# A change to a kernel

A Trainium2 kernel in Tile. Each change is traced through the code before it is run; then its result is given, and at the end why.

## The inputs

From the reference program:

~~~python
D_MODEL = 1024
BATCH = 1
SEQ = 256
DEPTH = 2
HEAD_DIM = 64
BLOCK = 128
A_GROUPS = ((128, 1), (512, 4), (2048, 16))
A_HEADS = 12
A_W = A_HEADS * HEAD_DIM
B_Q_HEADS = 16
B_KV_HEADS = 2
B_WINDOW = 128
B_QW = B_Q_HEADS * HEAD_DIM
B_KVW = B_KV_HEADS * HEAD_DIM
C_HEADS = 8
C_KEY_DIM = 64
C_VAL_DIM = 128
C_CHUNK = 128
C_QK = C_HEADS * C_KEY_DIM
C_V = C_HEADS * C_VAL_DIM
N_BRANCH = 3
D_FF = 2816
ROPE_THETA = 10000.0
LN_EPS = 1e-5
ALPHA = (2.0 * DEPTH) ** 0.25
BETA = (8.0 * DEPTH) ** -0.25
IN_SPLITS = (A_W, A_W, A_W, A_W, A_W, A_W, A_W, A_W, A_W, B_QW, B_KVW, B_KVW, C_QK, C_QK, C_V, C_V, N_BRANCH * D_MODEL)
V_COLS = (2, 5, 8, 11, 14)
IN_COLS = sum(IN_SPLITS)
kernel_name = 'hybrid_dilated_swa_retention_macaron_deepnorm'
_drawn_inputs = setup_inputs
def setup_inputs(seed: int = 0) -> dict:
    key = jax.random.key(seed)
    ks = jax.random.split(key, 20)
    f32 = jnp.float32
    def nrm(k, shape, scale):
        return jax.random.normal(k, shape, f32) * scale
    x = jax.random.normal(ks[0], (BATCH, SEQ, D_MODEL), f32)
    offsets = jax.random.randint(ks[1], (BATCH, 1), 0, 4096, dtype=jnp.int32)
    positions = (jnp.arange(SEQ, dtype=jnp.int32)[None, :] + offsets).astype(jnp.int32)
    col_scale = jnp.concatenate([jnp.full((n,), BETA if i in V_COLS else 1.0, f32) for i, n in enumerate(IN_SPLITS)])
    w_in = nrm(ks[2], (DEPTH, D_MODEL, IN_COLS), D_MODEL ** -0.5) * col_scale
    gate_bias = nrm(ks[3], (DEPTH, N_BRANCH * D_MODEL), 0.02)
    attn_sinks = nrm(ks[4], (DEPTH, B_Q_HEADS), 0.5)
    w_proj_a = nrm(ks[5], (DEPTH, A_W, D_MODEL), BETA * A_W ** -0.5)
    w_proj_b = nrm(ks[6], (DEPTH, B_QW, D_MODEL), BETA * B_QW ** -0.5)
    w_proj_c = nrm(ks[7], (DEPTH, C_V, D_MODEL), BETA * C_V ** -0.5)
    w_out = nrm(ks[8], (DEPTH, D_MODEL, D_MODEL), BETA * D_MODEL ** -0.5)
    ffn1_up = nrm(ks[9], (DEPTH, D_MODEL, 2 * D_FF), D_MODEL ** -0.5)
    ffn1_down = nrm(ks[10], (DEPTH, D_FF, D_MODEL), BETA * D_FF ** -0.5)
    ffn2_up = nrm(ks[11], (DEPTH, D_MODEL, 2 * D_FF), D_MODEL ** -0.5)
    ffn2_down = nrm(ks[12], (DEPTH, D_FF, D_MODEL), BETA * D_FF ** -0.5)
    ln1_g = 1.0 + nrm(ks[13], (DEPTH, D_MODEL), 0.02)
    ln1_b = nrm(ks[14], (DEPTH, D_MODEL), 0.02)
    ln2_g = 1.0 + nrm(ks[15], (DEPTH, D_MODEL), 0.02)
    ln2_b = nrm(ks[16], (DEPTH, D_MODEL), 0.02)
    ln3_g = 1.0 + nrm(ks[17], (DEPTH, D_MODEL), 0.02)
    ln3_b = nrm(ks[18], (DEPTH, D_MODEL), 0.02)
    return {'x': x, 'positions': positions, 'w_in': w_in, 'gate_bias': gate_bias, 'attn_sinks': attn_sinks,
            'w_proj_a': w_proj_a, 'w_proj_b': w_proj_b, 'w_proj_c': w_proj_c, 'w_out': w_out,
            'ffn1_up': ffn1_up, 'ffn1_down': ffn1_down, 'ffn2_up': ffn2_up, 'ffn2_down': ffn2_down,
            'ln1_g': ln1_g, 'ln1_b': ln1_b, 'ln2_g': ln2_g, 'ln2_b': ln2_b, 'ln3_g': ln3_g, 'ln3_b': ln3_b}
def setup_inputs(seed=0):
    import zlib
    import numpy as np
    out = dict(_drawn_inputs(seed))
    spreads = {}
    factors = {'gate_bias': 64.0, 'attn_sinks': 25.19, 'w_proj_a': 4.295, 'w_proj_b': 4.003}
    for name, (base, spread) in spreads.items():
        noise = np.random.default_rng([zlib.crc32(name.encode()), seed]).standard_normal(out[name].shape)
        drawn = base * np.exp(spread * noise) if base else spread * noise
        out[name] = __import__('jax').numpy.asarray(drawn.astype(out[name].dtype))
    for name, factor in factors.items():
        out[name] = (out[name] * factor).astype(out[name].dtype)
    return out
~~~

## The kernel

This version passes the check below. Parts that the changes do not touch are left out, as marked.

~~~python
import math
from collections import deque
from contextlib import ExitStack
import numpy as np
import concourse.bass as bass
import concourse.tile as tile
from concourse import mybir
F32 = mybir.dt.float32
F32R = mybir.dt.float32r
I32 = mybir.dt.int32
AF = mybir.ActivationFunctionType
OP = mybir.AluOpType
PS = bass.MemoryType.PSUM
S, D, DEPTH, DFF = 256, 1024, 2, 2816
NA, HB, HC = 12, 16, 8
ALPHA = float(np.float32((2.0 * DEPTH) ** 0.25))
EPS = float(np.float32(1e-5))
NEG = -1e30
AW = 768
OFF_QB = 9 * AW
OFF_KB = OFF_QB + 1024
OFF_CQ = OFF_KB + 256
OFF_CK = OFF_CQ + 512
OFF_CV = OFF_CK + 512
OFF_CG = OFF_CV + 1024
OFF_G = OFF_CG + 1024
PI_ORDER = np.concatenate([np.arange(0, S, 2), np.arange(1, S, 2)])
def up_cols(j):
    return np.concatenate([np.arange(256 * j, 256 * j + 256), DFF + np.arange(256 * j, 256 * j + 256)])
def a_cols(part, s):
    return part * AW + 256 * s + np.arange(256)
def mixer_chunks():
    out = []
    for n in range(2):
        out.append(("bq", n, OFF_QB + 512 * n + np.arange(512)))
    out.append(("bkv", 0, np.concatenate([OFF_KB + np.arange(256), a_cols(8, 0)])))
    for s in range(3):
        for g in range(3):
            out.append(("aqk", (s, g), np.concatenate([a_cols(3 * g, s), a_cols(3 * g + 1, s)])))
        out.append(("av12", s, np.concatenate([a_cols(2, s), a_cols(5, s)])))
        if s == 1:
            out.append(("av3", 1, np.concatenate([a_cols(8, 1), a_cols(8, 2)])))
    out.append(("cq", 0, OFF_CQ + np.arange(512)))
    out.append(("ck", 0, OFF_CK + np.arange(512)))
    for n in range(2):
        out.append(("cg", n, OFF_CG + 512 * n + np.arange(512)))
    for n in range(2):
        out.append(("cv", n, OFF_CV + 512 * n + np.arange(512)))
    return out
def k_groups(kt):
    r = kt % 4
    return ([(0, r)] if r else []) + [(k, 4) for k in range(r, kt, 4)]
def plan():
    out = []
    std = lambda n: 512 * n + np.arange(512)
    def ffn(w):
        for j in range(11):
            out.append((w + "_up", "up", j, up_cols(j), 8))
        for n in range(2):
            out.append((w + "_down", "down", n, std(n), 22))
    ffn("ffn1")
    for kind, arg, cols in mixer_chunks():
        out.append(("w_in", kind, arg, cols, 8))
    for b, (w, kt) in enumerate((("w_proj_a", 6), ("w_proj_b", 8), ("w_proj_c", 8))):
        for n in range(2):
            out.append(("w_in", "gate", (b, n), OFF_G + 1024 * b + std(n), 8))
        for n in range(2):
            out.append((w, "proj", (b, n), std(n), kt))
    for n in range(2):
        out.append(("w_out", "out", n, std(n), 8))
    ffn("ffn2")
    return out
def unit_order():
    p = plan()
    units, outs = [], []
    for c, (_, kind, _, _, kt) in enumerate(p):
        if kind == "out":
            outs.append(c)
            if len(outs) == 2:
                units += [(c2, k, n) for k, n in k_groups(8) for c2 in outs]
        else:
            units += [(c, k, n) for k, n in k_groups(kt)]
    return p, units
def masks():
    pos = PI_ORDER
# ... lines 86 to 99 left out
def decay():
    f = np.float32
    h = np.arange(HC, dtype=f)
    lg = np.log1p(-np.exp2(f(-5.0) - h))
    i = np.arange(256, dtype=f)
    rel = i[None, :] - np.arange(128, dtype=f)[:, None]
    t = np.exp(lg[:, None, None] * np.maximum(rel, f(0.0)))
    t = np.where(rel >= 0, t, f(0.0)) * f(0.125)
    return np.ascontiguousarray(t.transpose(1, 0, 2)).astype(f)
class Kernel:
    PREP = 3
    STAGE = 3
    def __init__(self, ctx, tc, a):
        self.tc, self.nc, self.a = tc, tc.nc, a
        self.ctx = ctx
        pool = lambda n, **k: ctx.enter_context(tc.tile_pool(name=n, **k))
        self.per = pool("per", bufs=1)
        self.wst = pool("wst", bufs=self.STAGE)
        self.whl = pool("whl", bufs=4)
        self.sml = pool("sml", bufs=4)
        self.acc = pool("acc", bufs=4, space=PS)
        self.pt = pool("pt", bufs=2, space=PS)
        self.p1 = pool("p1", bufs=1, space=PS)
        self.tasks, self.fresh = [[], []], []
        self.waiting = deque()
        self.fast = False
        self.now = 0
    def start(self, gen):
        self.fresh.append(gen)
    def queue(self, gen):
        self.waiting.append((self.now + 2, gen))
    def tick(self, half):
        alive = []
        for g in self.tasks[half]:
            try:
                next(g)
                alive.append(g)
            except StopIteration:
                pass
        if self.waiting and self.waiting[0][0] <= self.now and (half == 1 or self.fast):
            g = self.waiting.popleft()[1]
            next(g)
            alive.append(g)
        self.tasks[half] = alive + self.fresh
        self.fresh = []
        self.now += 1
    def busy(self):
        return self.waiting or self.fresh or self.tasks[0] or self.tasks[1]
    def drain(self):
        while self.busy():
            self.tick(0)
            self.tick(1)
# ... lines 152 to 163 left out
        for c, k, n, _ in self.units:
# ... lines 165 to 169 left out
    def dma_until(self, u):
        while self.dma_next <= min(u, len(self.units) - 1):
            _, _, n, off = self.units[self.dma_next]
            t = self.wst.tile([128, 4, 512], F32, name="ws")
            w = self.a["w"]
            src = bass.AP(tensor=w.tensor, offset=w.offset + off, ap=[[n * 512, 128], [1, n * 512]])
            if self.dma_next:
                self.nc.sync.dma_start(t[:, :n].rearrange("p k n -> p (k n)"), src)
            else:
                for k in range(n):
                    src = bass.AP(tensor=w.tensor, offset=w.offset + off + 512 * k, ap=[[n * 512, 128], [1, 512]])
                    self.nc.sync.dma_start(t[:, k], src)
            self.staged[self.dma_next] = t
            self.dma_next += 1
    def hi_until(self, u):
        while self.hi_next <= min(u, len(self.units) - 1):
            v = self.hi_next
            n = self.units[v][2]
            self.dma_until(v)
            wh = self.whl.tile([128, 4, 512], F32R, name="wh")
            wl = self.whl.tile([128, 4, 512], F32R, name="wl")
            self.ready[v] = (wh, wl)
            if v:
                self.nc.scalar.activation(wh[:, :n], self.staged[v][:, :n], AF.Copy)
            self.hi_next += 1
    def lo_until(self, u):
        self.hi_until(u)
        while self.lo_next <= min(u, len(self.units) - 1):
            v = self.lo_next
            n = self.units[v][2]
            ws = self.staged.pop(v)
            wh, wl = self.ready[v]
            if v:
                self.nc.vector.tensor_tensor(wl[:, :n], ws[:, :n], wh[:, :n].bitcast(F32), op=OP.subtract)
            else:
                for k in range(n):
                    self.split(wh[:, k], wl[:, k], ws[:, k])
            self.lo_next += 1
            self.dma_until(v + self.STAGE)
    def mm_unit(self, u, t):
        nc = self.nc
        c, k0, n, _ = self.units[u]
        ch = self.chunks[c]
        self.fast = ch["kind"] in ("cq", "ck", "cg", "cv") or len(self.waiting) > 0 and self.waiting[0][1].__name__ == "b_item"
        if ch["ps"][t] is None:
            ch["ps"][t] = self.acc.tile([128, 512], F32, name="acc")
        ps = ch["ps"][t]
        wh, wl = self.ready[u]
        if ch["kind"] == "gate" and ch["arg"][1] == 0 and k0 == 0 and t == 0:
            self.drain()
            self.queue_yT(ch["arg"][0], 6 if ch["arg"][0] == 0 else 8)
        ch["left"][t] -= 1
        parts = self.lhs(ch, t)
        for c0, c1, f in parts:
            for k in range(n):
                h, l = f(k0 + k)
                first = k0 + k == 0 and c0 == 0
                last = ch["left"][t] == 0 and k == n - 1
                kw = dict(skip_group_check=len(parts) > 1)
                nc.tensor.matmul(ps[:, c0:c1], l, wh[:, k, c0:c1], start=first, stop=False, **kw)
                nc.tensor.matmul(ps[:, c0:c1], h, wl[:, k, c0:c1], start=False, stop=False, **kw)
                nc.tensor.matmul(ps[:, c0:c1], h, wh[:, k, c0:c1], start=False, stop=last, **kw)
        if ch["left"][t] == 0:
            getattr(self, "done_" + ch["kind"])(ch, t, ps)
            ch["ps"][t] = None
    def lhs(self, ch, t):
        kind = ch["kind"]
        def nat(hi, lo):
            return lambda k: (hi(k)[:, 128 * t:128 * t + 128], lo(k)[:, 128 * t:128 * t + 128])
        def perm(v):
            return v.rearrange("p (a c) -> p c a", c=2)[:, t]
# ... lines 241 to 248 left out
        else:
            f = nat(lambda k: self.xT[0][:, k, :], lambda k: self.xT[1][:, k, :])
            p = lambda k: (perm(self.xT[0][:, k, :]), perm(self.xT[1][:, k, :]))
            if kind in ("aqk", "av12", "av3"):
                f = p
            elif kind == "bkv":
                return [(0, 256, f), (256, 512, p)]
        return [(0, 512, f)]
    def setup(self):
        nc, a = self.nc, self.a
        self.x = [self.per.tile([128, 1024], F32, name=f"x{t}") for t in range(2)]
        for t in range(2):
            nc.scalar.dma_start(self.x[t], a["x"][128 * t:128 * t + 128])
        self.dma_until(self.STAGE - 1)
        self.ident = self.per.tile([128, 128], F32, name="ident")
        nc.scalar.dma_start(self.ident, a["ident"])
        self.xT = [self.per.tile([128, 8, 256], F32R, name=f"xT{i}") for i in range(2)]
        self.mask = self.per.tile([128, 1280], F32, name="mask")
        self.g = self.per.tile([128, 1024], F32, name="gain")
        self.b = self.per.tile([128, 1024], F32, name="bias")
        self.sink = self.per.tile([128, DEPTH, HB], F32, name="sink")
        self.nhalf = self.per.tile([128, 4], F32, name="nhalf")
        nc.vector.memset(self.nhalf, -0.5)
        self.cos = self.per.tile([128, 4, 32], F32, name="cos")
        self.sin = self.per.tile([128, 4, 64], F32, name="sin")
        self.st = [self.per.tile([128, 2, 6], F32, name=f"st{t}") for t in range(2)]
    def late_setup(self):
        nc, a = self.nc, self.a
        nc.scalar.dma_start(self.mask, a["mask"])
        sk = a["attn_sinks"]
        nc.scalar.dma_start(self.sink, bass.AP(tensor=sk.tensor, offset=sk.offset, ap=[[0, 128], [HB, DEPTH], [1, HB]]))
        with ExitStack() as c:
            p = c.enter_context(self.tc.tile_pool(name="trig", bufs=1))
            pos = p.tile([128, 4], I32, name="pos")
            nc.scalar.dma_start(pos, a["pos"])
            inv = p.tile([128, 32], F32, name="inv")
            iv = a["inv"]
            nc.scalar.dma_start(inv, bass.AP(tensor=iv.tensor, offset=iv.offset, ap=[[0, 128], [1, 32]]))
            pf = p.tile([128, 4], F32, name="pf")
            nc.vector.tensor_copy(pf, pos)
            ang = p.tile([128, 4, 32], F32, name="ang")
            for j in range(4):
                nc.vector.tensor_scalar(ang[:, j], inv, pf[:, j:j + 1], None, op0=OP.mult)
            n = p.tile([128, 4, 32], F32, name="n")
            nc.vector.tensor_scalar(n, ang, float(1.0 / (2.0 * math.pi)), None, op0=OP.mult)
            nc.vector.tensor_scalar(n, n, 12582912.0, None, op0=OP.add)
            nc.vector.tensor_scalar(n, n, 12582912.0, None, op0=OP.subtract)
            rest = 2.0 * math.pi
            for bits in (7, 7, 7, 24):
                e = math.floor(math.log2(rest))
                q = 2.0 ** (e - bits + 1)
                part = round(rest / q) * q if bits == 24 else math.floor(rest / q) * q
                rest -= part
                nc.vector.scalar_tensor_tensor(ang, n, -float(part), ang, op0=OP.mult, op1=OP.add)
            lim = 3.1415925
            nc.vector.tensor_scalar(ang, ang, lim, -lim, op0=OP.min, op1=OP.max)
            nc.scalar.activation(self.sin[:, :, 32:64], ang, AF.Sin)
            neg = p.tile([128, 4, 32], F32, name="neg")
            nc.vector.tensor_scalar(neg, ang, -1.0, None, op0=OP.mult)
            nc.vector.tensor_tensor(ang, ang, neg, op=OP.max)
            nc.vector.tensor_scalar(ang, ang, -1.0, math.pi / 2.0, op0=OP.mult, op1=OP.add)
            nc.scalar.activation(self.cos, ang, AF.Sin)
            nc.vector.tensor_scalar(self.sin[:, :, 0:32], self.sin[:, :, 32:64], -1.0, None, op0=OP.mult)
    def load_gain(self, which, l):
        nc = self.nc
        for t, n in ((self.g, "g"), (self.b, "b")):
            v = self.a[f"ln{which}_{n}"]
            nc.sync.dma_start(t, bass.AP(tensor=v.tensor, offset=v.offset + l * D, ap=[[0, 128], [1, D]]))
    def split(self, hi, lo, ps):
        self.nc.scalar.activation(hi, ps, AF.Copy)
        self.nc.vector.tensor_tensor(lo, ps, hi.bitcast(F32), op=OP.subtract)
    def x_transposes(self, t):
        nc = self.nc
        for j in range(2):
            ps = self.pt.tile([128, 4, 128], F32, name="T")
            for k in range(4):
                c = 512 * j + 128 * k
                nc.tensor.transpose(ps[:, k], self.x[t][:, c:c + 128], self.ident)
            sl = lambda v: v[:, 4 * j:4 * j + 4, 128 * t:128 * t + 128]
            self.split(sl(self.xT[0]), sl(self.xT[1]), ps)
    def residual(self, t, n, ps, scale):
        nc = self.nc
        xs = self.x[t][:, 512 * n:512 * n + 512]
        nc.vector.scalar_tensor_tensor(xs, xs, scale, ps, op0=OP.mult, op1=OP.add)
        nc.vector.bn_stats(self.st[t][:, n], xs)
    def norm(self, t, eps):
        nc = self.nc
        mv = self.sml.tile([128, 2], F32, name="mv")
        nc.vector.bn_aggr(mv, self.st[t])
        rs = self.sml.tile([128, 1], F32, name="rs")
# ... lines 339 to 345 left out
    def done_up(self, ch, t, ps):
        nc, j = self.nc, ch["arg"]
        sa = self.fp.tile([128, 256], F32, name="sa", bufs=2)
        nc.scalar.activation(sa, ps[:, :256], AF.Silu)
        if t == 0:
            self.h = self.fp.tile([128, 2, 256], F32, name="h", bufs=2)
        nc.vector.tensor_tensor(self.h[:, t], sa, ps[:, 256:], op=OP.mult)
        if t == 1:
            self.start(self.h_transposes(j, self.h))
    def h_transposes(self, j, h):
        nc = self.nc
        ps = self.pt.tile([128, 2, 256], F32, name="T")
        for b in range(2):
            for t in range(2):
                nc.tensor.transpose(ps[:, b, 128 * t:128 * t + 128], h[:, t, 128 * b:128 * b + 128], self.ident)
        self.split(self.hT[0][:, 2 * j:2 * j + 2], self.hT[1][:, 2 * j:2 * j + 2], ps)
        yield
    def done_down(self, ch, t, ps):
        n = ch["arg"]
        self.residual(t, n, ps, 2.0 * ALPHA)
        if n == 1:
            self.norm(t, 4.0 * EPS)
    def rope(self, dst, ps, trig, heads):
        nc = self.nc
        cos, sin = self.cos[:, trig], self.sin[:, trig]
        w = 64 * heads
        t1 = self.mp.tile([128, 512], F32, name="rt", bufs=2)
        t2 = self.mp.tile([128, 512], F32, name="rt", bufs=2)
        v = lambda x: x.rearrange("p (h d) -> p h d", d=64)
        hv = lambda x, i: v(x)[:, :, 32 * i:32 * i + 32]
        u = lambda x: x.rearrange("p (h d) -> p h d", d=32)
        nc.vector.tensor_tensor(u(t1[:, :w]), u(ps), cos[:, None, :].to_broadcast([128, 2 * heads, 32]), op=OP.mult)
        for i in range(2):
            nc.vector.tensor_tensor(hv(t2[:, :w], i), hv(ps, 1 - i),
                                    sin[:, None, 32 * i:32 * i + 32].to_broadcast([128, heads, 32]), op=OP.mult)
        nc.vector.tensor_tensor(dst, t1[:, :w], t2[:, :w], op=OP.add)
    def qk_task(self, ro, slab, t, srcs):
        nc = self.nc
        ps = self.pt.tile([128, 4, 128], F32, name="T")
        for i, c in enumerate(srcs):
            nc.tensor.transpose(ps[:, i], c, self.ident)
        nc.scalar.activation(slab[:, :len(srcs), 128 * t:128 * t + 128], ps[:, :len(srcs)], AF.Copy)
        yield
    def roped(self, ch, t, ps, trig, slab):
        ro = self.mp.tile([128, 512], F32, name="ro", bufs=2)
        self.rope(ro, ps, trig, 8)
        self.start(self.qk_task(ro, slab, t, [ro[:, 128 * b:128 * b + 128] for b in range(4)]))
    def new_slab(self):
        return self.mp.tile([128, 4, 256], F32, name="slab", bufs=6)
    def done_aqk(self, ch, t, ps):
        s, g = ch["arg"]
        if t == 0:
            self.aqk[s, g] = self.new_slab()
        self.roped(ch, t, ps, 2 + t, self.aqk[s, g])
    def va(self, s):
        if s not in self.av:
            self.av[s] = self.mp.tile([128, 3, 2, 256], F32, name="va", bufs=2)
        return self.av[s]
    def done_av12(self, ch, t, ps):
        s = ch["arg"]
        self.nc.scalar.activation(self.va(s)[:, 0:2, t], ps.rearrange("p (g c) -> p g c", g=2), AF.Copy)
        if t == 1 and s != 1:
            self.queue_a(s)
    def done_av3(self, ch, t, ps):
        for s in (1, 2):
            self.nc.scalar.activation(self.va(s)[:, 2, t], ps[:, 256 * s - 256:256 * s], AF.Copy)
        if t == 1:
            self.queue_a(1)
    def done_bkv(self, ch, t, ps):
        nc = self.nc
        nc.scalar.activation(self.va(0)[:, 2, t], ps[:, 256:], AF.Copy)
        if t == 0:
            self.kb = self.mp.tile([128, 2, 256], F32, name="kb", bufs=1)
            self.vb = self.mp.tile([128, 2, 128], F32, name="vb", bufs=1)
        nc.scalar.activation(self.vb[:, t], ps[:, 128:256], AF.Copy)
        ro = self.mp.tile([128, 512], F32, name="ro", bufs=2)
        self.rope(ro[:, :128], ps[:, :128], t, 2)
        nc.vector.tensor_copy(ro[:, 128:384].rearrange("p (g r d) -> p g r d", g=2, r=2),
                              ro[:, :128].rearrange("p (g d) -> p g d", g=2)[:, :, None, :].to_broadcast([128, 2, 2, 64]))
        self.start(self.qk_task(ro, self.kb, t, [ro[:, 128:256], ro[:, 256:384]]))
        if t == 1:
            for n in range(2):
                for h in range(8):
                    self.queue(self.b_item(n, h))
    def queue_a(self, s):
        for h in range(4):
            for t in range(2):
                self.queue(self.a_item(s, h, t))
    def at(self):
        return self.mp.tile([128, 512], F32, name="at", bufs=4)
    def transpose_p(self, P, n):
        nc = self.nc
        ps = self.pt.tile([128, 512], F32, name="T")
        for i in range(n):
            nc.tensor.transpose(ps[:, 128 * i:128 * i + 128], P[:, 128 * i:128 * i + 128], self.ident)
        T = self.at()
        nc.scalar.activation(T[:, :128 * n], ps[:, :128 * n], AF.Copy)
        return T
    def a_item(self, s, h, t):
        nc = self.nc
        if h == 0 and t == 0:
            self.a_den[s] = self.sml.tile([128, 2, 4], F32, name="aden", bufs=2)
            if s == 0:
                self.y[0] = self.mp.tile([128, 2, 1024], F32, name="y", bufs=3)
        den = self.a_den[s]
        r = slice(64 * (h % 2), 64 * (h % 2) + 64)
        b = h // 2
        tq = slice(128 * t, 128 * t + 128)
        Sp = self.p1.tile([128, 512], F32, name="S")
        for g in range(3):
            k = self.aqk[s, g]
            dst, keys = ((slice(0, 256), slice(0, 256)), (slice(256, 384), tq), (slice(384, 512), tq))[g]
            nc.tensor.matmul(Sp[:, dst], k[r, b, tq], k[r, 2 + b, keys], start=True, stop=True)
        P = self.at()
        mx = self.sml.tile([128, 1], F32, name="mx")
        nc.vector.tensor_tensor_reduce(out=P, in0=Sp, in1=self.mask[:, 512 * t:512 * t + 512], op0=OP.add, op1=OP.max,
                                       scale=1.0, scalar=-3e38, accum_out=mx)
        nc.vector.tensor_scalar(mx, mx, -0.125, None, op0=OP.mult)
        nc.scalar.activation(P, P, AF.Exp, bias=mx, scale=0.125, accum_out=den[:, t, h:h + 1])
        yield
        T = self.transpose_p(P, 4)
        yield
        if h == 0 and t == 0:
            self.a_u[s] = self.p1.tile([128, 2, 4, 64], F32, name="U")
        U = self.a_u[s]
        v = self.av[s][:, :, :, 64 * h:64 * h + 64]
        for i, (g, kt) in enumerate(((0, 0), (0, 1), (1, t), (2, t))):
            nc.tensor.matmul(U[:, t, h], T[:, 128 * i:128 * i + 128], v[:, g, kt], start=i == 0, stop=i == 3)
        if h == 3 and t == 1:
            rd = self.sml.tile([128, 2, 4], F32, name="ard", bufs=2)
            nc.vector.reciprocal(rd, den)
            for tt in range(2):
                nc.vector.tensor_tensor(self.y[0][:, tt, 256 * s:256 * s + 256].rearrange("p (h d) -> p h d", d=64),
                                        U[:, tt], rd[:, tt, :, None].to_broadcast([128, 4, 64]), op=OP.mult)
        yield
    def done_bq(self, ch, t, ps):
        n = ch["arg"]
        if t == 0:
            self.bq[n] = self.new_slab()
        self.roped(ch, t, ps, t, self.bq[n])
    def b_item(self, n, h):
        nc, l = self.nc, self.layer
        q = h // 4
        if h == 0 and n == 0:
            self.y[1] = self.mp.tile([128, 2, 1024], F32, name="y", bufs=3)
        if h % 4 == 0:
            self.b_den[n, q] = self.sml.tile([128, 2, 4], F32, name="bden", bufs=2)
            self.b_es[n, q] = self.sml.tile([128, 2, 4], F32, name="bes", bufs=2)
        den, es = self.b_den[n, q], self.b_es[n, q]
        r = slice(64 * (h % 2), 64 * (h % 2) + 64)
        Q, K = self.bq[n][r, h // 2], self.kb[r, n]
        Sp = self.p1.tile([128, 512], F32, name="S")
        nc.tensor.matmul(Sp[:, 0:128], Q[:, 0:128], K[:, 0:128], start=True, stop=True)
        nc.tensor.matmul(Sp[:, 128:384], Q[:, 128:256], K, start=True, stop=True)
        P = self.at()
        mx = self.sml.tile([128, 2], F32, name="bmx")
        cols = (slice(0, 128), slice(128, 384))
        mask = (self.mask[:, 1152:1280], self.mask[:, 1024:1280])
        for t in range(2):
            nc.vector.tensor_tensor_reduce(out=P[:, cols[t]], in0=Sp[:, cols[t]],
                                           in1=mask[t], op0=OP.add, op1=OP.max, scale=1.0, scalar=-3e38, accum_out=mx[:, t:t + 1])
        sk = self.sink[:, l, 8 * n + h:8 * n + h + 1]
        nc.vector.tensor_scalar(mx, mx, 0.125, sk, op0=OP.mult, op1=OP.max)
        nm = self.sml.tile([128, 2], F32, name="bnm")
        nc.vector.tensor_scalar(nm, mx, -1.0, None, op0=OP.mult)
        for t in range(2):
            nc.scalar.activation(P[:, cols[t]], P[:, cols[t]], AF.Exp, bias=nm[:, t:t + 1], scale=0.125,
                                 accum_out=den[:, t, h % 4:h % 4 + 1])
        nc.scalar.activation(es[:, :, h % 4], mx, AF.Exp, bias=sk, scale=-1.0)
        yield
        T = self.transpose_p(P, 3)
        yield
        if h % 4 == 0:
            self.b_u[n, q] = self.p1.tile([128, 2, 4, 64], F32, name="U")
        U = self.b_u[n, q]
        v = self.vb[:, :, 64 * n:64 * n + 64]
        nc.tensor.matmul(U[:, 0, h % 4], T[:, 0:128], v[:, 0], start=True, stop=True)
        nc.tensor.matmul(U[:, 1, h % 4], T[:, 128:256], v[:, 0], start=True, stop=False)
        nc.tensor.matmul(U[:, 1, h % 4], T[:, 256:384], v[:, 1], start=False, stop=True)
        if h % 4 == 3:
            nc.vector.tensor_tensor(den, den, es, op=OP.add)
            rd = self.sml.tile([128, 2, 4], F32, name="brd", bufs=2)
            nc.vector.reciprocal(rd, den)
            for t in range(2):
                c0 = 512 * n + 256 * q
                nc.vector.tensor_tensor(self.y[1][:, t, c0:c0 + 256].rearrange("p (h d) -> p h d", d=64),
                                        U[:, t], rd[:, t, :, None].to_broadcast([128, 4, 64]), op=OP.mult)
        yield
    def done_cq(self, ch, t, ps):
        if t == 0:
            self.cqk = [self.new_slab(), None]
        self.roped(ch, t, ps, t, self.cqk[0])
    def done_ck(self, ch, t, ps):
        if t == 0:
            self.cqk[1] = self.new_slab()
        self.roped(ch, t, ps, t, self.cqk[1])
        if t == 1:
            self.dec = []
            for i in range(2):
                d = self.new_slab()
                self.nc.gpsimd.dma_start(d, self.a["decay"][:, 4 * i:4 * i + 4])
                self.dec.append(d)
    def done_cg(self, ch, t, ps):
        n = ch["arg"]
        if n == 0 and t == 0:
            self.y[2] = self.mp.tile([128, 2, 1024], F32, name="y", bufs=3)
        self.nc.scalar.activation(self.y[2][:, t, 512 * n:512 * n + 512], ps, AF.Silu)
    def done_cv(self, ch, t, ps):
        n = ch["arg"]
        if t == 0:
            self.cv[n] = self.mp.tile([128, 2, 512], F32, name="va", bufs=2)
        self.nc.scalar.activation(self.cv[n][:, t], ps, AF.Copy)
        if t == 1:
            for h in range(4):
                self.queue(self.c_item(4 * n + h))
    def c_item(self, h):
        nc = self.nc
        r = slice(64 * (h % 2), 64 * (h % 2) + 64)
        Q, K = self.cqk[0][r, h // 2], self.cqk[1][r, h // 2]
        Sp = self.p1.tile([128, 512], F32, name="S")
        nc.tensor.matmul(Sp[:, 0:256], K[:, 0:128], Q, start=True, stop=True)
        nc.tensor.matmul(Sp[:, 256:384], K[:, 128:256], Q[:, 128:256], start=True, stop=True)
        A = self.at()
        dec = self.dec[h // 4][:, h % 4]
        nc.vector.tensor_tensor(A[:, 0:256], Sp[:, 0:256], dec, op=OP.mult)
        nc.vector.tensor_tensor(A[:, 256:384], Sp[:, 256:384], dec[:, 0:128], op=OP.mult)
        yield
        if h % 2 == 0:
            self.c_u = self.p1.tile([128, 2, 2, 128], F32, name="U")
        U = self.c_u
        v = self.cv[h // 4][:, :, 128 * (h % 4):128 * (h % 4) + 128]
        nc.tensor.matmul(U[:, 0, h % 2], A[:, 0:128], v[:, 0], start=True, stop=True)
        nc.tensor.matmul(U[:, 1, h % 2], A[:, 128:256], v[:, 0], start=True, stop=False)
        nc.tensor.matmul(U[:, 1, h % 2], A[:, 256:384], v[:, 1], start=False, stop=True)
        if h % 2 == 1:
            st = self.sml.tile([128, 4, 6], F32, name="cst", bufs=2)
            mv = self.sml.tile([128, 4, 2], F32, name="cmv", bufs=2)
            for i in range(4):
                nc.vector.bn_stats(st[:, i], U[:, i // 2, i % 2])
                nc.vector.bn_aggr(mv[:, i], st[:, i:i + 1])
            rs = self.sml.tile([128, 4], F32, name="crs", bufs=2)
            nc.vector.tensor_scalar(rs, mv[:, :, 1], EPS, None, op0=OP.add)
            nc.gpsimd.tensor_tensor(rs, rs, self.nhalf, op=OP.pow)
            z = self.y[2].rearrange("p t (h d) -> p t h d", d=128)[:, :, h - 1:h + 1]
            for i in range(4):
                nc.vector.scalar_tensor_tensor(z[:, i // 2, i % 2], U[:, i // 2, i % 2], mv[:, i, 0:1],
                                               z[:, i // 2, i % 2], op0=OP.subtract, op1=OP.mult)
            for t in range(2):
                nc.vector.tensor_tensor(z[:, t], z[:, t], rs[:, 2 * t:2 * t + 2, None].to_broadcast([128, 2, 128]),
                                        op=OP.mult)
        yield
    def queue_yT(self, br, nb):
        self.yT[br] = []
        for j in range(0, nb, 4):
            self.yT[br].append(tuple(self.mp.tile([128, 4, 256], F32R, name="slab", bufs=6) for _ in range(2)))
        for half in range(2):
            self.tasks[half].append(self.yT_task(br, range(2 * half, nb, 4)))
    def yT_task(self, br, blocks):
        nc = self.nc
        for b in blocks:
            ps = self.pt.tile([128, 2, 256], F32, name="T")
            for i in range(2):
                for t in range(2):
                    if br == 0:
                        dst = ps[:, i].rearrange("p (a c) -> p c a", c=2)[:, t]
                    else:
                        dst = ps[:, i, 128 * t:128 * t + 128]
                    nc.tensor.transpose(dst, self.y[br][:, t, 128 * (b + i):128 * (b + i) + 128], self.ident)
            hi, lo = self.yT[br][b // 4]
            self.split(hi[:, b % 4:b % 4 + 2], lo[:, b % 4:b % 4 + 2], ps)
            yield
    def done_gate(self, ch, t, ps):
        nc, (br, n), l = self.nc, ch["arg"], ch["layer"]
        if t == 0:
            gb = self.a["gate_bias"]
            self.gb = self.mp.tile([128, 512], F32, name="rt", bufs=2)
            nc.sync.dma_start(self.gb, bass.AP(tensor=gb.tensor, offset=gb.offset + l * 3 * D + br * D + 512 * n,
                                               ap=[[0, 128], [1, 512]]))
        g = self.at()
        self.gate[n, t] = g
        nc.vector.tensor_tensor(g, ps, self.gb, op=OP.add)
        nc.scalar.activation(g, g, AF.Sigmoid)
    def done_proj(self, ch, t, ps):
        nc, (br, n) = self.nc, ch["arg"]
        sl = slice(512 * n, 512 * n + 512)
        if br == 0 and n == 0 and t == 0:
            self.m = self.mp.tile([128, 2, 1024], F32, name="y", bufs=3)
        g = self.gate[n, t]
        m = self.m[:, t, sl]
        if br == 0:
            nc.vector.tensor_tensor(m, ps, g, op=OP.mult)
        else:
            nc.vector.tensor_tensor(g, ps, g, op=OP.mult)
            nc.vector.tensor_tensor(m, m, g, op=OP.add)
        if br == 2:
            if t == 0:
                self.mT.append(tuple(self.mp.tile([128, 4, 256], F32R, name="slab", bufs=6) for _ in range(2)))
            if t == 1:
                self.start(self.mT_task(n))
    def mT_task(self, n):
        nc = self.nc
        for b in range(0, 4, 2):
            ps = self.pt.tile([128, 2, 256], F32, name="T")
            for i in range(2):
                for t in range(2):
                    c = 512 * n + 128 * (b + i)
                    nc.tensor.transpose(ps[:, i, 128 * t:128 * t + 128], self.m[:, t, c:c + 128], self.ident)
            hi, lo = self.mT[n]
            self.split(hi[:, b:b + 2], lo[:, b:b + 2], ps)
        yield
    def done_out(self, ch, t, ps):
        n = ch["arg"]
        self.residual(t, n, ps, ALPHA)
        if n == 1:
            self.norm(t, EPS)
    def open_phase(self, kind, l):
        es = ExitStack()
        if kind == "ffn":
            self.fp = es.enter_context(self.tc.tile_pool(name="ffn", bufs=1, reuse_waits="tile"))
            self.hT = [self.fp.tile([128, 22, 256], F32R, name=f"hT{i}") for i in range(2)]
        else:
            self.mp = es.enter_context(self.tc.tile_pool(name="mix", bufs=1, reuse_waits="tile"))
# ... lines 668 to 672 left out
    def run(self):
        self.build_units()
        self.setup()
        W = 3
        which = {"ffn1": 1, "mix": 2, "ffn2": 3}
        phases = []
        for u, (c, _, _, _) in enumerate(self.units):
# ... lines 680 to 683 left out
        for i, ((l, name), s, e) in enumerate(phases):
            es = self.open_phase("mix" if name == "mix" else "ffn", l)
            if i == 0:
                self.x_transposes(0)
# ... lines 688 to 690 left out
            for u in (s, s + 1):
                self.mm_unit(u, 0)
            if i == 0:
                self.late_setup()
            self.hi_until(s + W)
            if i:
                self.x_transposes(1)
            self.mm_unit(s + 2, 0)
            self.lo_until(s + W)
            self.load_gain(which[name], l)
            for j in range(W):
                self.mm_unit(s + j, 1)
                self.tick(1)
# ... lines 704 to 729 left out
    def phase_name(self, c):
        g = self.chunks[c]["gemm"]
        return g[:4] if g.startswith("ffn") else "mix"
def build(tc, a):
    with ExitStack() as ctx:
        k = Kernel(ctx, tc, a)
        ctx.enter_context(tc.manual_schedule())
        k.run()
# ... lines 738 to 748 left out
    pos = get("positions").astype(np.int32).reshape(S)
# ... lines 750 to 761 left out
def INV_FREQ():
    return np.power(np.float32(10000.0), -np.arange(32, dtype=np.float32) / np.float32(32)).astype(np.float32)
def kernel(**inputs):
# ... lines 765 to 768 left out
    for name, v in host_arrays(inputs).items():
        arrays[f"in_{name}_dram"] = v
        aps[name] = nc.dram_tensor(f"in_{name}_dram", v.shape, mybir.dt.from_np(v.dtype), kind="ExternalInput").ap()
    aps["out"] = nc.dram_tensor("out_0_dram", (1, S, D), F32, kind="ExternalOutput").ap()
# ... lines 773 to 777 left out
~~~

## The check

Each version is built for the chip and then run in the instruction-level simulator with its race detector on. The run must end, and the outputs must be finite and agree with the reference within bounds. A version can fail by a data race, a semaphore race, a deadlock, NaN or inf, wrong values, a read of memory that it has not written, or a refusal by the build. The simulator fills memory that was never written with NaN and refuses most reads of bytes that still belong to an earlier tile. Tile gives a tile its slot at its first write; tiles of one tag take their slots in the order in which the code first writes them, while other ready work may be reordered; a deadlock over slots is found when the kernel is built.

## Change 1, to the kernel above

~~~diff
--- before.py
+++ after.py
@@ -34,18 +34,18 @@
     for n in range(2):
         out.append(("bq", n, OFF_QB + 512 * n + np.arange(512)))
     out.append(("bkv", 0, np.concatenate([OFF_KB + np.arange(256), a_cols(8, 0)])))
+    out.append(("cq", 0, OFF_CQ + np.arange(512)))
+    out.append(("ck", 0, OFF_CK + np.arange(512)))
+    for n in range(2):
+        out.append(("cv", n, OFF_CV + 512 * n + np.arange(512)))
     for s in range(3):
         for g in range(3):
             out.append(("aqk", (s, g), np.concatenate([a_cols(3 * g, s), a_cols(3 * g + 1, s)])))
         out.append(("av12", s, np.concatenate([a_cols(2, s), a_cols(5, s)])))
         if s == 1:
             out.append(("av3", 1, np.concatenate([a_cols(8, 1), a_cols(8, 2)])))
-    out.append(("cq", 0, OFF_CQ + np.arange(512)))
-    out.append(("ck", 0, OFF_CK + np.arange(512)))
     for n in range(2):
         out.append(("cg", n, OFF_CG + 512 * n + np.arange(512)))
-    for n in range(2):
-        out.append(("cv", n, OFF_CV + 512 * n + np.arange(512)))
     return out
 def k_groups(kt):
     r = kt % 4
@@ -61,7 +61,7 @@
     ffn("ffn1")
     for kind, arg, cols in mixer_chunks():
         out.append(("w_in", kind, arg, cols, 8))
-    for b, (w, kt) in enumerate((("w_proj_a", 6), ("w_proj_b", 8), ("w_proj_c", 8))):
+    for b, w, kt in ((1, "w_proj_b", 8), (2, "w_proj_c", 8), (0, "w_proj_a", 6)):
         for n in range(2):
             out.append(("w_in", "gate", (b, n), OFF_G + 1024 * b + std(n), 8))
         for n in range(2):
@@ -109,6 +109,7 @@
 class Kernel:
     PREP = 3
     STAGE = 3
+    SLABS = 8
     def __init__(self, ctx, tc, a):
         self.tc, self.nc, self.a = tc, tc.nc, a
         self.ctx = ctx
@@ -210,7 +211,7 @@
         nc = self.nc
         c, k0, n, _ = self.units[u]
         ch = self.chunks[c]
-        self.fast = ch["kind"] in ("cq", "ck", "cg", "cv") or len(self.waiting) > 0 and self.waiting[0][1].__name__ == "b_item"
+        self.fast = len(self.waiting) > 4
         if ch["ps"][t] is None:
             ch["ps"][t] = self.acc.tile([128, 512], F32, name="acc")
         ps = ch["ps"][t]
@@ -257,15 +258,15 @@
     def setup(self):
         nc, a = self.nc, self.a
         self.x = [self.per.tile([128, 1024], F32, name=f"x{t}") for t in range(2)]
-        for t in range(2):
-            nc.scalar.dma_start(self.x[t], a["x"][128 * t:128 * t + 128])
-        self.dma_until(self.STAGE - 1)
         self.ident = self.per.tile([128, 128], F32, name="ident")
         nc.scalar.dma_start(self.ident, a["ident"])
+        nc.sync.dma_start(self.x[0][:, :512], a["x"][:128, :512])
+        nc.scalar.dma_start(self.x[0][:, 512:], a["x"][:128, 512:])
+        self.dma_until(1)
+        nc.scalar.dma_start(self.x[1], a["x"][128:])
+        self.dma_until(self.STAGE - 1)
         self.xT = [self.per.tile([128, 8, 256], F32R, name=f"xT{i}") for i in range(2)]
         self.mask = self.per.tile([128, 1280], F32, name="mask")
-        self.g = self.per.tile([128, 1024], F32, name="gain")
-        self.b = self.per.tile([128, 1024], F32, name="bias")
         self.sink = self.per.tile([128, DEPTH, HB], F32, name="sink")
         self.nhalf = self.per.tile([128, 4], F32, name="nhalf")
         nc.vector.memset(self.nhalf, -0.5)
@@ -273,47 +274,50 @@
         self.sin = self.per.tile([128, 4, 64], F32, name="sin")
         self.st = [self.per.tile([128, 2, 6], F32, name=f"st{t}") for t in range(2)]
     def late_setup(self):
-        nc, a = self.nc, self.a
-        nc.scalar.dma_start(self.mask, a["mask"])
-        sk = a["attn_sinks"]
-        nc.scalar.dma_start(self.sink, bass.AP(tensor=sk.tensor, offset=sk.offset, ap=[[0, 128], [HB, DEPTH], [1, HB]]))
-        with ExitStack() as c:
-            p = c.enter_context(self.tc.tile_pool(name="trig", bufs=1))
-            pos = p.tile([128, 4], I32, name="pos")
-            nc.scalar.dma_start(pos, a["pos"])
-            inv = p.tile([128, 32], F32, name="inv")
-            iv = a["inv"]
-            nc.scalar.dma_start(inv, bass.AP(tensor=iv.tensor, offset=iv.offset, ap=[[0, 128], [1, 32]]))
-            pf = p.tile([128, 4], F32, name="pf")
-            nc.vector.tensor_copy(pf, pos)
-            ang = p.tile([128, 4, 32], F32, name="ang")
-            for j in range(4):
-                nc.vector.tensor_scalar(ang[:, j], inv, pf[:, j:j + 1], None, op0=OP.mult)
-            n = p.tile([128, 4, 32], F32, name="n")
-            nc.vector.tensor_scalar(n, ang, float(1.0 / (2.0 * math.pi)), None, op0=OP.mult)
-            nc.vector.tensor_scalar(n, n, 12582912.0, None, op0=OP.add)
-            nc.vector.tensor_scalar(n, n, 12582912.0, None, op0=OP.subtract)
-            rest = 2.0 * math.pi
-            for bits in (7, 7, 7, 24):
-                e = math.floor(math.log2(rest))
-                q = 2.0 ** (e - bits + 1)
-                part = round(rest / q) * q if bits == 24 else math.floor(rest / q) * q
-                rest -= part
-                nc.vector.scalar_tensor_tensor(ang, n, -float(part), ang, op0=OP.mult, op1=OP.add)
-            lim = 3.1415925
-            nc.vector.tensor_scalar(ang, ang, lim, -lim, op0=OP.min, op1=OP.max)
-            nc.scalar.activation(self.sin[:, :, 32:64], ang, AF.Sin)
-            neg = p.tile([128, 4, 32], F32, name="neg")
-            nc.vector.tensor_scalar(neg, ang, -1.0, None, op0=OP.mult)
-            nc.vector.tensor_tensor(ang, ang, neg, op=OP.max)
-            nc.vector.tensor_scalar(ang, ang, -1.0, math.pi / 2.0, op0=OP.mult, op1=OP.add)
-            nc.scalar.activation(self.cos, ang, AF.Sin)
-            nc.vector.tensor_scalar(self.sin[:, :, 0:32], self.sin[:, :, 32:64], -1.0, None, op0=OP.mult)
-    def load_gain(self, which, l):
-        nc = self.nc
+        nc, a, p = self.nc, self.a, self.fp
+        sk, iv = a["attn_sinks"], a["inv"]
+        pos = p.tile([128, 4], I32, name="pos")
+        inv = p.tile([128, 32], F32, name="inv")
+        q = nc.gpsimd
+        q.dma_start(pos, a["pos"])
+        q.dma_start(inv, bass.AP(tensor=iv.tensor, offset=iv.offset, ap=[[0, 128], [1, 32]]))
+        q.dma_start(self.sink, bass.AP(tensor=sk.tensor, offset=sk.offset, ap=[[0, 128], [HB, DEPTH], [1, HB]]))
+        q.dma_start(self.mask, a["mask"])
+        for _ in range(6):
+            yield
+        pf = p.tile([128, 4], F32, name="pf")
+        ang = p.tile([128, 4, 32], F32, name="ang")
+        n = p.tile([128, 4, 32], F32, name="n")
+        nc.vector.tensor_copy(pf, pos)
+        for j in range(4):
+            nc.vector.tensor_scalar(ang[:, j], inv, pf[:, j:j + 1], None, op0=OP.mult)
+        yield
+        nc.vector.tensor_scalar(n, ang, float(1.0 / (2.0 * math.pi)), None, op0=OP.mult)
+        nc.vector.tensor_scalar(n, n, 12582912.0, None, op0=OP.add)
+        nc.vector.tensor_scalar(n, n, 12582912.0, None, op0=OP.subtract)
+        yield
+        rest = 2.0 * math.pi
+        for bits in (7, 7, 7, 24):
+            u = 2.0 ** (math.floor(math.log2(rest)) - bits + 1)
+            part = round(rest / u) * u if bits == 24 else math.floor(rest / u) * u
+            rest -= part
+            nc.vector.scalar_tensor_tensor(ang, n, -float(part), ang, op0=OP.mult, op1=OP.add)
+        yield
+        lim = 3.1415925
+        nc.vector.tensor_scalar(ang, ang, lim, -lim, op0=OP.min, op1=OP.max)
+        nc.scalar.activation(self.sin[:, :, 32:64], ang, AF.Sin)
+        nc.vector.tensor_scalar(n, ang, -1.0, None, op0=OP.mult)
+        nc.vector.tensor_tensor(ang, ang, n, op=OP.max)
+        yield
+        nc.vector.tensor_scalar(ang, ang, -1.0, math.pi / 2.0, op0=OP.mult, op1=OP.add)
+        nc.scalar.activation(self.cos, ang, AF.Sin)
+        nc.vector.tensor_scalar(self.sin[:, :, 0:32], self.sin[:, :, 32:64], -1.0, None, op0=OP.mult)
+        yield
+    def load_gain(self, which, l, tiles):
+        self.g, self.b = tiles
         for t, n in ((self.g, "g"), (self.b, "b")):
             v = self.a[f"ln{which}_{n}"]
-            nc.sync.dma_start(t, bass.AP(tensor=v.tensor, offset=v.offset + l * D, ap=[[0, 128], [1, D]]))
+            self.nc.gpsimd.dma_start(t, bass.AP(tensor=v.tensor, offset=v.offset + l * D, ap=[[0, 128], [1, D]]))
     def split(self, hi, lo, ps):
         self.nc.scalar.activation(hi, ps, AF.Copy)
         self.nc.vector.tensor_tensor(lo, ps, hi.bitcast(F32), op=OP.subtract)
@@ -391,7 +395,9 @@
         self.rope(ro, ps, trig, 8)
         self.start(self.qk_task(ro, slab, t, [ro[:, 128 * b:128 * b + 128] for b in range(4)]))
     def new_slab(self):
-        return self.mp.tile([128, 4, 256], F32, name="slab", bufs=6)
+        return self.mp.tile([128, 4, 256], F32, name="slab", bufs=self.SLABS)
+    def new_y(self):
+        return self.mp.tile([128, 2, 1024], F32, name="y", bufs=3)
     def done_aqk(self, ch, t, ps):
         s, g = ch["arg"]
         if t == 0:
@@ -413,10 +419,11 @@
             self.queue_a(1)
     def done_bkv(self, ch, t, ps):
         nc = self.nc
-        nc.scalar.activation(self.va(0)[:, 2, t], ps[:, 256:], AF.Copy)
         if t == 0:
+            self.y[0] = self.new_y()
             self.kb = self.mp.tile([128, 2, 256], F32, name="kb", bufs=1)
             self.vb = self.mp.tile([128, 2, 128], F32, name="vb", bufs=1)
+        nc.scalar.activation(self.y[0][:, t, 768:], ps[:, 256:], AF.Copy)
         nc.scalar.activation(self.vb[:, t], ps[:, 128:256], AF.Copy)
         ro = self.mp.tile([128, 512], F32, name="ro", bufs=2)
         self.rope(ro[:, :128], ps[:, :128], t, 2)
@@ -445,8 +452,6 @@
         nc = self.nc
         if h == 0 and t == 0:
             self.a_den[s] = self.sml.tile([128, 2, 4], F32, name="aden", bufs=2)
-            if s == 0:
-                self.y[0] = self.mp.tile([128, 2, 1024], F32, name="y", bufs=3)
         den = self.a_den[s]
         r = slice(64 * (h % 2), 64 * (h % 2) + 64)
         b = h // 2
@@ -468,9 +473,12 @@
         if h == 0 and t == 0:
             self.a_u[s] = self.p1.tile([128, 2, 4, 64], F32, name="U")
         U = self.a_u[s]
-        v = self.av[s][:, :, :, 64 * h:64 * h + 64]
         for i, (g, kt) in enumerate(((0, 0), (0, 1), (1, t), (2, t))):
-            nc.tensor.matmul(U[:, t, h], T[:, 128 * i:128 * i + 128], v[:, g, kt], start=i == 0, stop=i == 3)
+            if s == 0 and g == 2:
+                v = self.y[0][:, kt, 768 + 64 * h:832 + 64 * h]
+            else:
+                v = self.av[s][:, g, kt, 64 * h:64 * h + 64]
+            nc.tensor.matmul(U[:, t, h], T[:, 128 * i:128 * i + 128], v, start=i == 0, stop=i == 3)
         if h == 3 and t == 1:
             rd = self.sml.tile([128, 2, 4], F32, name="ard", bufs=2)
             nc.vector.reciprocal(rd, den)
@@ -482,12 +490,12 @@
         n = ch["arg"]
         if t == 0:
             self.bq[n] = self.new_slab()
+            if n == 0:
+                self.y[1] = self.new_y()
         self.roped(ch, t, ps, t, self.bq[n])
     def b_item(self, n, h):
         nc, l = self.nc, self.layer
         q = h // 4
-        if h == 0 and n == 0:
-            self.y[1] = self.mp.tile([128, 2, 1024], F32, name="y", bufs=3)
         if h % 4 == 0:
             self.b_den[n, q] = self.sml.tile([128, 2, 4], F32, name="bden", bufs=2)
             self.b_es[n, q] = self.sml.tile([128, 2, 4], F32, name="bes", bufs=2)
@@ -546,12 +554,15 @@
                 self.nc.gpsimd.dma_start(d, self.a["decay"][:, 4 * i:4 * i + 4])
                 self.dec.append(d)
     def done_cg(self, ch, t, ps):
+        nc, n = self.nc, ch["arg"]
+        z = self.mp.tile([128, 512], F32, name="rt", bufs=2)
+        nc.scalar.activation(z, ps, AF.Silu)
+        y = self.y[2][:, t, 512 * n:512 * n + 512]
+        nc.vector.tensor_tensor(y, y, z, op=OP.mult)
+    def done_cv(self, ch, t, ps):
         n = ch["arg"]
         if n == 0 and t == 0:
-            self.y[2] = self.mp.tile([128, 2, 1024], F32, name="y", bufs=3)
-        self.nc.scalar.activation(self.y[2][:, t, 512 * n:512 * n + 512], ps, AF.Silu)
-    def done_cv(self, ch, t, ps):
-        n = ch["arg"]
+            self.y[2] = self.new_y()
         if t == 0:
             self.cv[n] = self.mp.tile([128, 2, 512], F32, name="va", bufs=2)
         self.nc.scalar.activation(self.cv[n][:, t], ps, AF.Copy)
@@ -569,6 +580,7 @@
         dec = self.dec[h // 4][:, h % 4]
         nc.vector.tensor_tensor(A[:, 0:256], Sp[:, 0:256], dec, op=OP.mult)
         nc.vector.tensor_tensor(A[:, 256:384], Sp[:, 256:384], dec[:, 0:128], op=OP.mult)
+        yield
         yield
         if h % 2 == 0:
             self.c_u = self.p1.tile([128, 2, 2, 128], F32, name="U")
@@ -586,23 +598,22 @@
             rs = self.sml.tile([128, 4], F32, name="crs", bufs=2)
             nc.vector.tensor_scalar(rs, mv[:, :, 1], EPS, None, op0=OP.add)
             nc.gpsimd.tensor_tensor(rs, rs, self.nhalf, op=OP.pow)
-            z = self.y[2].rearrange("p t (h d) -> p t h d", d=128)[:, :, h - 1:h + 1]
+            r = self.y[2].rearrange("p t (h d) -> p t h d", d=128)[:, :, h - 1:h + 1]
             for i in range(4):
-                nc.vector.scalar_tensor_tensor(z[:, i // 2, i % 2], U[:, i // 2, i % 2], mv[:, i, 0:1],
-                                               z[:, i // 2, i % 2], op0=OP.subtract, op1=OP.mult)
-            for t in range(2):
-                nc.vector.tensor_tensor(z[:, t], z[:, t], rs[:, 2 * t:2 * t + 2, None].to_broadcast([128, 2, 128]),
-                                        op=OP.mult)
-        yield
+                nc.vector.tensor_scalar(r[:, i // 2, i % 2], U[:, i // 2, i % 2], mv[:, i, 0:1], rs[:, i:i + 1],
+                                        op0=OP.subtract, op1=OP.mult)
+        yield
+    def pair(self):
+        return tuple(self.mp.tile([128, 4, 256], F32R, name="slab", bufs=self.SLABS) for _ in range(2))
     def queue_yT(self, br, nb):
-        self.yT[br] = []
-        for j in range(0, nb, 4):
-            self.yT[br].append(tuple(self.mp.tile([128, 4, 256], F32R, name="slab", bufs=6) for _ in range(2)))
+        self.yT[br] = {}
         for half in range(2):
             self.tasks[half].append(self.yT_task(br, range(2 * half, nb, 4)))
     def yT_task(self, br, blocks):
         nc = self.nc
         for b in blocks:
+            if b // 4 not in self.yT[br]:
+                self.yT[br][b // 4] = self.pair()
             ps = self.pt.tile([128, 2, 256], F32, name="T")
             for i in range(2):
                 for t in range(2):
@@ -628,20 +639,23 @@
     def done_proj(self, ch, t, ps):
         nc, (br, n) = self.nc, ch["arg"]
         sl = slice(512 * n, 512 * n + 512)
-        if br == 0 and n == 0 and t == 0:
-            self.m = self.mp.tile([128, 2, 1024], F32, name="y", bufs=3)
+        if br == 1 and n == 0 and t == 0:
+            self.m = self.new_y()
         g = self.gate[n, t]
         m = self.m[:, t, sl]
-        if br == 0:
+        if br == 1:
             nc.vector.tensor_tensor(m, ps, g, op=OP.mult)
         else:
             nc.vector.tensor_tensor(g, ps, g, op=OP.mult)
             nc.vector.tensor_tensor(m, m, g, op=OP.add)
-        if br == 2:
+        if br == 0:
             if t == 0:
-                self.mT.append(tuple(self.mp.tile([128, 4, 256], F32R, name="slab", bufs=6) for _ in range(2)))
+                self.mT.append(self.pair())
             if t == 1:
                 self.start(self.mT_task(n))
+                if n == 1:
+                    self.load_gain(2, ch["layer"], [self.mp.tile([128, 1024], F32, name="slab", bufs=self.SLABS)
+                                                    for _ in range(2)])
     def mT_task(self, n):
         nc = self.nc
         for b in range(0, 4, 2):
@@ -691,13 +705,14 @@
             for u in (s, s + 1):
                 self.mm_unit(u, 0)
             if i == 0:
-                self.late_setup()
+                self.start(self.late_setup())
             self.hi_until(s + W)
             if i:
                 self.x_transposes(1)
             self.mm_unit(s + 2, 0)
             self.lo_until(s + W)
-            self.load_gain(which[name], l)
+            if name != "mix":
+                self.load_gain(which[name], l, [self.fp.tile([128, 1024], F32, name=f"gain{j}") for j in range(2)])
             for j in range(W):
                 self.mm_unit(s + j, 1)
                 self.tick(1)
~~~

### Trace

1. Hunks, in order.
   - `mixer_chunks`: cq, ck, cv move ahead of the aqk chunks; cg is now last.
   - `plan`: projection order becomes b, c, a.
   - `SLABS = 8`: tag `slab` grows from 6 to 8 slots.
   - `mm_unit`: `fast` becomes `len(self.waiting) > 4`.
   - `setup`: x loads are split and reordered; the permanent gain and bias tiles go.
   - `late_setup`: a generator, tiles in `self.fp`, loads on gpsimd.
   - `load_gain`: caller's tiles, gpsimd queue.
   - `done_bkv`, `a_item`: group 3's first V lives in `y[0][:, t, 768:]`.
   - `done_bq`, `done_cv`: allocate `y[1]`, `y[2]`.
   - `done_cg`, `c_item`: the gate multiply moves to cg; one more yield.
   - `queue_yT`, `yT_task`: lazy pairs in a dict.
   - `done_proj`: `m` starts at br 1, ends at br 0, then loads gains into `slab` tiles.
   - `run`: starts the generator; gains from `fp` in ffn phases.

2. Space. In mix, `per` loses two [128,1024] F32 tiles, 8192 bytes, and `slab` gains 2 × 4096 = 8192. The peak is unchanged. In ffn the gains return in `fp`, with about 1.2 KiB of trig tiles. `fp` holds hT 45056, sa 2048, h 4096 and gains 8192, well below mix (slabs 32768, y 24576, va 12288 and more).

3. Trig. `p = self.fp` is read on the first `next`, inside layer 0's ffn1. `start` puts the generator in `fresh`, and the next `tick(1)` adopts it. It needs about a dozen ticks of one half; ffn1 has eleven up chunks of two units each. `n` is rewritten as -ang after its last use, so `max(ang, n)` is |ang|. The name `u` does not shadow the queue `q`.

4. Ticks: the main loop is partly left out; one tick per unit and half is taken from `self.mm_unit(s + j, 1)` / `self.tick(1)`. A chunk of kt 8 is two units, four ticks. Let bkv's end be T. Sixteen b_items pop from T+2, one per tick. cv0 ends at T+12 and adds four c_items, cv1 at T+16 four more, so `len > 4` keeps the fast rate until about T+21. b_items are popped by T+18, c_items by about T+30.

5. Does `slab` run dry? First tiles: bq0, bq1, cq, ck, dec0, dec1, aqk(0,0), aqk(0,1): eight. The ninth, aqk(0,2), is written near T+27; bq0's last reader `b_item(0,7)` was popped near T+9. aqk(1,0), near T+35, needs bq1, last read near T+18. aqk(1,1), (1,2), (2,0) and (2,1) take the slots of cq, ck and the two dec tiles, whose readers were issued by T+30; aqk(2,2), near T+63, needs aqk(0,0). The s=0 a_items queued at T+32 pop at T+34..37, then every other tick to T+44. Every needed release precedes its writer.

6. Does `va` with 2 slots close a cycle? Tiles: cv0, cv1, va0, va1, va2. va0 near T+30 needs cv0, last read near T+25. va1 near T+46 needs cv1, last read near T+34. va2 at av3, near T+50, needs va0: the last s=0 a_item pops at T+44 and does its U matmul at T+48. That is in time, and earlier relative to its writer than before, since four of those items now pop at the fast rate.

7. Does U's single bank mix owners? b_item and a_item have two yields before their U segment's end, U work being the third segment. c_item formerly reached U after one yield, so a c_item behind a b_item could overtake. The added `yield` makes U work four ticks after pop for all three, so pop order is U order. Each start/stop group in that bank closes before the next opens; clearing bits leaves finished columns' data, as the Trainium skill's PSUM page states.

8. `at`, 4 slots, at one item per tick: before a transpose copy three items hold one tile each, and T makes four; P is then released and the new pop takes it. A c_item holds its A for four ticks, and its reader runs in the tick before the pop. The count stays at four.

9. Tag `y`: 3 slots. y0 is now first written in bkv, then y1, y2. `m = self.new_y()` comes in proj b while y0 and y2 still await transposes. If slots rotated strictly, `m` would wait on y0 for ever. The passing code settles this: there y1 was first written before y0, and `m` came at proj a while y1 was still unread, so a free slot is taken, not the oldest. Here y1 is consumed by `yT_task(1)` during the two gate chunks, before proj b.

10. Contents. `a_item` reads `y[0][:, kt, 768 + 64h : 832 + 64h]`, at most column 1024; bkv wrote both t. Outputs use columns 0..767 for s = 0..2, so V is not overwritten. va0's unwritten group 2 is never read, by `s == 0 and g == 2`. `done_cg` reads y2 after all c_items were issued. The c math, (U - mean)·rs then times silu, equals the former product. `tensor_scalar` has one PSUM tensor and two fp32 [P,1] pointers of one dtype, as the VectorE page requires.

11. yT and tail. Half 0 takes b = 0, 4 and half 1 takes 2, 6 (only 2 for br 0), so whichever comes first creates the pair. `lhs` for proj is left out; a dict keyed 0 and 1 answers the same integer index. yT1 takes four slabs free after the drain, yT2 four more, yT0 reuses yT1's after proj b, mT[0] reuses yT2's after proj c. The gain DMAs are issued in the last `done_proj`, before mT[1]'s first write; the slots either needs belong to yT2 or yT0, whose matmuls are all already issued. Nothing later in that queue is needed to free them.

12. Gains: `norm` is partly left out; it is called from `done_down` and `done_out`, after that phase's load and before the next `load_gain` rebinds `self.g`.

13. Setup: x[0] halves cover columns 0..511 and 512..1023, x[1] rows 128 on; `x_transposes(0)` follows them.

14. Weighing. No fault followed from the printed lines. The riskiest access is `m` taking a y slot while y0 and y2 live, closed by yT_task's earlier transposes of y1; next is the U order, closed by the added `yield`. The forecast is a pass, with residual risk in the slot timing around the unseen main loop.

Verdict before the run: it passes the check (chance of passing: 80 in 100).

### Result

The version passed the check.

## Why change 1 passed

A near version deadlocked:

~~~text
DeadlockException: Deadlock detected!
Tile ws_2533 (needed by I-2534, InstDMACopy from kernel.py::178) is waiting for a slot of tag 'ws' (without tag= or offset=, a tile's tag is its name) of pool 'wst' (bufs=3); all of that tag's slots are held by ws_2308, ws_2385, ws_2460.
Tile U_2522 (needed by I-2523, InstMatmult from kernel.py::588) is waiting for a slot of tag 'U' (without tag= or offset=, a tile's tag is its name) of pool 'p1' (bufs=1); all of that tag's slots are held by U_2443.
If the tiles on a line above must be live at the same time, raise bufs= for their tag or give some of them another tag.
  line 787, in kernel: with tile.TileContext(nc) as tc:
~~~

From that version to this one:

~~~diff
--- before.py
+++ after.py
@@ -582,4 +582,5 @@
         nc.vector.tensor_tensor(A[:, 256:384], Sp[:, 256:384], dec[:, 0:128], op=OP.mult)
         yield
+        yield
         if h % 2 == 0:
             self.c_u = self.p1.tile([128, 2, 2, 128], F32, name="U")
~~~

The tightest place is tag `U`, `self.p1.tile([128, 2, 4, 64], F32, name="U")` and its [128, 2, 2, 128] form in `c_item`, in a pool with `bufs=1`. A U tile serves four `b_item`s or two `c_item`s, and its slot frees only after its last reader. `b_item` and `a_item` reach their U matmuls after two yields: score segment, `yield`, `transpose_p`, `yield`.

In the near version `c_item` had one yield before `if h % 2 == 0`. The change moves cq, ck and cv ahead of the aqk chunks, so c_items are queued close behind b_items and, with `fast`, pop one per tick. A c_item popped one tick after a b_item reaches its U segment two ticks after its own pop, one tick before that b_item does; popped two ticks after, it would reach it in the same tick, behind the b_item in the task list. A new U is asked for while the old one still has accessors to come.

The message fits: `U_2522`, needed by a matmul, waits for the slot held by `U_2443`; that the holder is a b-side tile is likely, since the message names no owner. The `ws` line, with three tiles holding `wst`, is likely the weight stream stuck behind the same stall.

The added `yield` gives all three item kinds the same distance from pop to U, so U tiles open and close in pop order.

On a chip. No chip run of this version is shown, and a pass in the simulator leaves that open.

The trace in hindsight. The forecast was right. Step 7 decided it: it named the overtaking c_item and the added `yield` as its cure. It framed the danger as one bank mixing owners; the near run shows a slot deadlock at build instead. Step 7's "U work four ticks after pop for all three" is supported by two yields at two ticks each, since a task advances only in its own half.

Step 14 is weak: it ranks `m` taking a y slot as riskiest and U order "next"; the near run shows U order was the one that broke. The pass settles the doubts on `slab`, `va`, `at` and `y` slots for this build. Steps 4 to 6 rested on the left-out main loop, and step 11 on the left-out part of `lhs`; step 12 on left-out `norm`.

To carry over. When a reordering makes different generator tasks share a one-slot PSUM tag, count the yields from pop to the first write of that tag in each kind: a task with fewer can ask for a new tile before an earlier task has finished with the old one.
